# A change to a kernel

A Trainium2 kernel in raw Bass. Each change is traced through the code before it is run; then its result is given, and at the end why.

## The inputs

From the reference program:

~~~python
D_MODEL = 1024
BATCH = 1
SEQ = 1024
DEPTH = 2
GRID_W = 64
CTX_LEN = 256
N_MIXERS = 2
D_RNN = 1024
RG_HEADS = 8
RG_BLOCK = D_RNN // RG_HEADS
RG_CONV = 4
RG_C = 8.0
POOL_WINDOWS = (2, 4, 8, 16)
N_POOL_GROUPS = len(POOL_WINDOWS)
POOL_GROUP = D_MODEL // N_POOL_GROUPS
D_FF = 3 * D_MODEL
FFN_CONV = 3
N_MOD = 6
N_RG_LAYERS = (DEPTH + 1) // 2
N_POOL_LAYERS = DEPTH // 2
EPS = 1e-6
kernel_name = "hybrid_rglru_pool_dit_trunk"
_drawn_inputs = setup_inputs
def setup_inputs(seed: int = 0) -> dict:
    key = jax.random.key(seed)
    ks = iter(jax.random.split(key, 32))
    f32 = jnp.float32
    def nrm(shape, scale):
        return jax.random.normal(next(ks), shape, f32) * scale
    a0 = jax.random.uniform(next(ks), (N_RG_LAYERS, 2, D_RNN), f32, 0.9, 0.999)
    return {
        "x": nrm((BATCH, SEQ, D_MODEL), 1.0),
        "c": nrm((BATCH, D_MODEL), 1.0),
        "ctx": nrm((BATCH, CTX_LEN, D_MODEL), 1.0),
        "c_ctx": nrm((D_MODEL,), 1.0),
        "ada_w": nrm((DEPTH, D_MODEL, N_MOD * D_MODEL), 0.5 * D_MODEL ** -0.5),
        "ada_b": nrm((DEPTH, N_MOD * D_MODEL), 0.01),
        "norm_pre_mix": 1.0 + nrm((DEPTH, D_MODEL), 0.05),
        "norm_post_mix": 1.0 + nrm((DEPTH, D_MODEL), 0.05),
        "norm_pre_ffn": 1.0 + nrm((DEPTH, D_MODEL), 0.05),
        "norm_post_ffn": 1.0 + nrm((DEPTH, D_MODEL), 0.05),
        "rg_w_in": nrm((N_RG_LAYERS, D_MODEL, 2 * D_RNN), D_MODEL ** -0.5),
        "rg_conv_w": nrm((N_RG_LAYERS, RG_CONV, D_RNN), RG_CONV ** -0.5),
        "rg_conv_b": nrm((N_RG_LAYERS, D_RNN), 0.01),
        "rg_gate_a_w": nrm((N_RG_LAYERS, 2, RG_HEADS, RG_BLOCK, RG_BLOCK), RG_BLOCK ** -0.5),
        "rg_gate_a_b": nrm((N_RG_LAYERS, 2, D_RNN), 0.01),
        "rg_gate_x_w": nrm((N_RG_LAYERS, 2, RG_HEADS, RG_BLOCK, RG_BLOCK), RG_BLOCK ** -0.5),
        "rg_gate_x_b": nrm((N_RG_LAYERS, 2, D_RNN), 0.01),
        "rg_lambda": jnp.log(a0) - jnp.log1p(-a0),
        "rg_w_out": nrm((N_RG_LAYERS, D_RNN, D_MODEL), D_RNN ** -0.5),
        "pool_w": nrm((N_POOL_LAYERS, N_POOL_GROUPS, POOL_GROUP, POOL_GROUP), POOL_GROUP ** -0.5),
        "pool_b": nrm((N_POOL_LAYERS, D_MODEL), 0.01),
        "pool_scale": 1.0 + nrm((N_POOL_LAYERS, D_MODEL), 0.1),
        "ffn_w_up": nrm((DEPTH, D_MODEL, 2 * D_FF), D_MODEL ** -0.5),
        "ffn_conv_w": nrm((DEPTH, FFN_CONV, D_FF), FFN_CONV ** -0.5),
        "ffn_conv_b": nrm((DEPTH, D_FF), 0.01),
        "ffn_w_down": nrm((DEPTH, D_FF, D_MODEL), D_FF ** -0.5),
    }
def setup_inputs(seed=0):
    import zlib
    import numpy as np
    out = dict(_drawn_inputs(seed))
    spreads = {}
    factors = {'ctx': 4.244,
     'norm_post_mix': 2.679,
     'norm_post_ffn': 2.917,
     'rg_conv_b': 6.093,
     'rg_gate_a_b': 39.289,
     'rg_gate_x_b': 23.543,
     'pool_b': 8.0,
     'ffn_conv_b': 8.0}
    for name, (base, spread) in spreads.items():
        noise = np.random.default_rng([zlib.crc32(name.encode()), seed]).standard_normal(out[name].shape)
        drawn = base * np.exp(spread * noise) if base else spread * noise
        out[name] = __import__('jax').numpy.asarray(drawn.astype(out[name].dtype))
    for name, factor in factors.items():
        out[name] = (out[name] * factor).astype(out[name].dtype)
    return out
~~~

## The kernel

This version passes the check below. Parts that the changes do not touch are left out, as marked.

~~~python
from contextlib import ExitStack
import concourse.bass as bass
from concourse import mybir
P = 128
D = 1024
T = 1024
NC_ = 256
KT = D // P
HF = 512
NH = 8
FJ = 3 * D // P
GW = 64
GR = T // GW
# ... lines 14 to 20 left out
for _name, _n in (("ada_b", 96), ("npre_mix", 16), ("npost_mix", 16), ("npre_ffn", 16), ("npost_ffn", 16),
                  ("rg_conv_w", 32), ("rg_conv_b", 8), ("gate_a_b", 16), ("gate_x_b", 16), ("lam", 16),
                  ("pool_b", 8), ("pool_scale", 8), ("ffn_conv_w", 144), ("ffn_conv_b", 48), ("cond", 16)):
    _COLS[_name] = _at
# ... lines 25 to 39 stand in the diff
        def sem(name):
            return top.enter_context(nc.semaphore(name))
        Y = sb("Y", [P, KT, T])
        slots = ("A", "B", "C")
        raw = {s: sb(f"raw{s}", [P, D]) for s in slots}
        W_hi = {s: sb(f"W{s}_hi", [P, D], F32R) for s in slots}
        W_lo = {s: sb(f"W{s}_lo", [P, D], F32R) for s in slots}
        S = [sb(f"S{i}", [P, T]) for i in range(2)]
# ... lines 48 to 56 left out
        ones = sb("ones", [P, P])
        eps = sb("eps", [P, 1])
        rms = sb("rms", [P, KT])
# ... lines 60 to 65 left out
        def overlay(*plan):
            with ExitStack() as scope:
                out = []
                for n, item in enumerate(plan):
                    if isinstance(item, tuple):
                        out.append(sb(*item, scope=scope))
                    else:
                        sb(f"gap_{plan[-1][0]}_{n}", [P, int(item * 256)], scope=scope)
            return out
        H_hi, H_lo = overlay(("H_hi", [P, KT, T], F32R), ("H_lo", [P, KT, T], F32R))
        ada_first, ctx_x, ctx_sq, diag_c = overlay(
            ("ada_first", [P, ADA0, D]), ("ctx_x", [P, KT, NC_]), ("ctx_sq", [P, KT, NC_]), ("diag_c", [P, 2, P]))
        rec, u, RA0, Hc_hi, Hc_lo, RA1, IB0, IB1, TH0, TH1, gw = overlay(
            64, ("rec", [P, TA + 3]), ("u", [P, TA]), ("RA0", [P, TA]), 1.25,
            ("Hc_hi", [P, KT, NC_], F32R), ("Hc_lo", [P, KT, NC_], F32R), ("RA1", [P, TA]),
            ("IB0", [P, TA]), ("IB1", [P, TA]), ("TH0", [P, TA]), ("TH1", [P, TA]), ("gw", [P, 4, P]))
        RA, IB, TH = (RA0, RA1), (IB0, IB1), (TH0, TH1)
        E0, E1, red = overlay(
            124, ("E0", [P, KT, P]), ("E1", [P, KT, P]), ("red", [P, 4, P]))
        E = (E0, E1)
        X, Ub, acc0, acc1, diag, F_hi, F_lo = overlay(
# ... lines 87 to 92 stand in the diff
            ("col_p", [P, GR, GW + 4]), ("row_p", [P, GR + 4, GW]), ("pt_p", [P, (GR + 3) * GW]))
        ps = top.enter_context(nc.psum_tensor("ps", [P, 8, 512], F32))
        AB01, AB23, AB45, AB67 = (ps[:, b:b + 2, :] for b in (0, 2, 4, 6))
        par_full, ctx_full, const_full = sem("par_full"), sem("ctx_full"), sem("const_full")
        x_full = [sem(f"x_full{q}") for q in range(4)]
        res_full = [sem(f"res_full{q}") for q in range(4)]
        ada_first_full = [sem(f"ada_first_full{q}") for q in range(4)]
        e_full = [sem(f"ada_full{i}") for i in range(2)]
        raw_full = {s: sem(f"raw_full_{s}") for s in slots}
        w_hi = {s: sem(f"w_hi_{s}") for s in slots}
        w_ready = {s: sem(f"w_ready_{s}") for s in slots}
        unit_done = {s: sem(f"unit_done_{s}") for s in "AB"}
# ... lines 105 to 108 left out
        ada_out, ada_added, coef_ready = sem("ada_out"), sem("ada_added"), sem("coef_ready")
# ... lines 110 to 116 left out
        h_ready = (sem("h_ready_even"), sem("h_ready_odd"))
        y_scaled, y_evac = sem("y_scaled"), sem("y_evac")
        x_new = (sem("x_new_even"), sem("x_new_odd"))
        rec_evac, conv_step, u_made = sem("rec_evac"), sem("conv_step"), sem("u_made")
        g_made, tanh_made, exp_made, sqrt_made = sem("g_made"), sem("tanh_made"), sem("exp_made"), sem("sqrt_made")
        mult_made, iu_made, b_made = sem("mult_made"), sem("iu_made"), sem("b_made")
        scan_ctx, scan_done, ysum_made, gy_made = sem("scan_ctx"), sem("scan_done"), sem("ysum_made"), sem("gy_made")
        u_evac, tap_done, conv_a, conv_done = sem("u_evac"), sem("tap_done"), sem("conv_a"), sem("conv_done")
        gelu_done, f_mul, f_hi, f_ready = sem("gelu_done"), sem("f_mul"), sem("f_hi"), sem("f_ready")
        d_done, d_added = sem("d_done"), sem("d_added")
        pads_ready, tile_affine = sem("pads_ready"), sem("tile_affine")
# ... lines 128 to 136 stand in the diff
            return par[:, bass.ds(c, w)]
        def flat(banks):
            return banks.rearrange("p a b -> p (a b)")
        def hs(h):
            return slice(h * HF, h * HF + HF)
# ... lines 142 to 144 left out
        POOL_TILES = {"p": (0, 1, 2, 3), "v": (4, 5, 6, 7)}
        POOL_GROUPS = (0, 2, 3, 1)
        POOL_OUT = tuple(2 * g + m for g in POOL_GROUPS for m in range(2))
        def last_odd_sum(dve, n, cols, count):
            dve.wait_ge(sq_made, 8 * n + 8 * count)
# ... lines 150 to 158 stand in the diff
            return w.bit_length() - 1
        def pool_steps(e, t):
            return sum(2 * window_stages(WINDOWS[k // 2]) + 1 for k in POOL_TILES[e][:t])
        def wait_new(eng, i, h, m):
            eng.wait_ge(x_new[m % 2], 8 * i + 4 * h + m // 2 + 1)
        @block.sync
        def _(sp_):
            def load_raw(s, n):
                if not (isinstance(n, int) and n == 0):
                    sp_.wait_ge(w_ready[s], n)
                sp_.dma_start(raw[s][:], {"A": wA, "B": wB, "C": wC}[s][n]).then_inc(raw_full[s], 16)
# ... lines 170 to 209 left out
            sp_.wait_ge(gy_made, NH)
            for q in range(4):
                load_x(q, X, res_full)
            load_raw("C", 0)
            for i in range(4):
                load_raw("A", NH + 2 + i)
                load_raw("B", NH + 2 + i)
# ... lines 217 to 229 stand in the diff
                with sp_.Fori(1, FJ - 2) as j:
                    ffn_loads(L, j)
# ... lines 232 to 245 stand in the diff
                    wait_new(sp_, 3, h, m)
                    sp_.dma_start(outT[:, m, hs(h)], X[:, m, hs(h)]).then_inc(out_done, 16)
            sp_.wait_ge(out_done, 16 * 2 * KT)
        @block.tensor
        def _(pe):
            def product(s, w_cols, pieces, first=True, last=True):
                for w, part in ((W_hi[s], 0), (W_hi[s], 1), (W_lo[s], 0)):
                    for out, hi, lo in pieces:
                        mm = pe.matmul(out, w[:, w_cols:w_cols + P], (hi, lo)[part],
                                       start=first and w is W_hi[s] and part == 0,
                                       stop=last and w is W_lo[s])
                return mm
            def piece(banks, hi, lo, k, h):
                return banks[:, h], hi[:, k, hs(h)], lo[:, k, hs(h)]
            def unit(s, n, banks):
                pe.wait_ge(w_ready[s], n + 1)
                for k in range(KT):
                    mm = product(s, k * P, [piece(banks, H_hi, H_lo, k, h) for h in range(2)], k == 0, k == KT - 1)
                mm.then_inc(unit_done[s], 1)
            def first_units(fill, units, h, context=None):
                for s, n, banks in units:
                    pe.wait_ge(w_ready[s], n + 1)
                    for k in range(KT):
# ... lines 269 to 272 left out
                        mm = product(s, k * P, pieces, k == 0, k == KT - 1)
                    if h == 1:
                        mm.then_inc(unit_done[s], 1)
            def ada_columns(n_red, n, out):
                pe.wait_ge(red_made, n_red)
                for i in range(n):
                    mm = pe.matmul(out[:, i:i + 1], red[:, i], ones[:, 0:1], start=True, stop=True)
                mm.then_inc(ada_out, 1)
            def square_sums(q, h):
                n = 2 * q + h
                pe.wait_ge(sum_even, 3 * n + 3)
                pe.wait_ge(sum_last, n + 1)
# ... lines 285 to 291 stand in the diff
                pe.wait_ge(diag_made, 2 * q + h + 1)
                pe.matmul(ps[:, rb_bank(q, h)], ones[:], diag[:, 4 * h:4 * h + 4], start=True, stop=True)\
                    .then_inc(rb_done, 1)
            def norm(q, h):
                square_sums(q, h)
                spread(q, h)
            pe.wait_ge(silu_done, 1)
            for n in range(ADA0):
                pe.wait_ge(ada_first_full[n // 4], 16)
                for k in range(KT):
                    mm = pe.matmul(ps[:, 2, 2 * n:2 * n + 2], ada_first[:, n, k * P:k * P + P], silu_c[:, k],
# ... lines 303 to 310 left out
            for t in range(2):
                for k in range(KT):
                    mm = pe.matmul(ps[:, 0, t:t + 1], ctx_sq[:, k, t * P:(t + 1) * P], ones[:, 0:1],
# ... lines 314 to 317 left out
            def head(hd, last=False):
# ... lines 319 to 325 left out
                for gi in range(4):
# ... lines 327 to 333 left out
                    for out, src in ((ps[:, b, 0:NC_], u[:, 0:NC_]), (ps[:, b + 1], u[:, LAT:LAT + HF]),
                                     (ps[:, b + 2], u[:, LAT + HF:TA])):
                        mm = pe.matmul(out, gw[:, gi], src, start=True, stop=True)
                    mm.then_inc(gate_done, 1)
                if not last:
# ... lines 339 to 341 left out
                    for k in range(KT):
                        pieces = [piece(ps[:, 1:3, :], H_hi, H_lo, k, h) for h in range(2)]
                        pieces.append((ps[:, 0, 0:NC_], Hc_hi[:, k], Hc_lo[:, k]))
                        mm = product(s, k * P, pieces, k == 0, k == KT - 1)
# ... lines 346 to 355 left out
            for ks in (range(KT - 1), range(KT - 1, KT)):
                for s, banks in (("A", AB01), ("B", AB23)):
                    pe.wait_ge(w_ready[s], NH + 1)
                    for k in ks:
                        wait_h(pe, 1, 0, k)
                        mm = product(s, k * P, [piece(banks, H_hi, H_lo, k, h) for h in range(2)],
                                     k == 0, k == KT - 1)
                    if KT - 1 in ks:
                        mm.then_inc(unit_done[s], 1)
            ada_columns(4 * NH, 4, ps[:, 4, 0:4])
            with pe.Fori(1, 4) as i:
                pe.wait_ge(y_evac, 2 * i - 1)
                unit("A", NH + i, AB01)
                pe.wait_ge(y_evac, 2 * i)
                unit("B", NH + i, AB23)
            pe.wait_ge(ada_added, NH + 1)
            norm(1, 0)
            norm(1, 1)
# ... lines 374 to 420 stand in the diff
                    norm(2 + 4 * L, h)
# ... lines 422 to 447 stand in the diff
        @block.scalar
        def _(act):
            A = act.activation
            def round_hi(s, n):
                act.wait_ge(raw_full[s], 16 * n + 16)
                if not (isinstance(n, int) and n == 0):
                    act.wait_ge(unit_done[s], n)
                A(W_hi[s][:], raw[s][:], ACT.Copy).then_inc(w_hi[s], 1)
            def round_down(L, j):
# ... lines 457 to 463 stand in the diff
                if p < 2:
                    dst = acc[p]
                    if q:
                        act.wait_ge(ssq_done, n - 1)
                else:
                    dst = S[p % 2]
                    if p >= 4:
                        act.wait_ge((sum_even, sum_odd)[p % 2], (3, 2)[p % 2] * n + p // 2 - 1)
                A(dst[:, hs(h)], src[:, hs(h)], ACT.Square).then_inc(sq_made, 1)
            def square_whole(q, p, src):
                if p < 2:
                    dst = acc[p]
                    act.wait_ge(ssq_done, 2 * q)
                else:
                    dst = S[p % 2]
                    if p >= 4:
                        act.wait_ge((sum_even, sum_odd)[p % 2], (6, 4)[p % 2] * q + 2 * (p // 2 - 1))
# ... lines 481 to 487 stand in the diff
                    act.wait_ge(x_scaled, 16 * i + 8 * h + k + 1)
                    c = 48 * L + 24 * ffn_part + k
                    if k % 2 == 0:
                        A(H_hi[:, k, hs(h)], Y[:, k, hs(h)], ACT.Identity, bias=M[:, c:c + 1]).then_inc(h_hi, 1)
                    else:
                        A(Y[:, k, hs(h)], Y[:, k, hs(h)], ACT.Identity, bias=M[:, c:c + 1]).then_inc(affine_made, 1)
                        act.wait_ge(affine_made, AFFINE_BASE[i] + 4 * h + k // 2 + 1)
                        A(H_hi[:, k, hs(h)], Y[:, k, hs(h)], ACT.Copy).then_inc(h_hi, 1)
# ... lines 496 to 560 left out
            for k in range(KT):
                act.wait_ge(gy_made, k + 1)
                A(H_hi[:, k], Y[:, k], ACT.Copy).then_inc(h_hi, 1)
            for m in range(KT):
                s, n = "AB"[m % 2], NH + m // 2
                act.wait_ge(unit_done[s], n + 1)
                A(Y[:, m], flat((AB01, AB23)[m % 2]), ACT.Copy).then_inc(y_evac, 1)
                round_hi(s, n + 1)
                act.wait_ge(y_evac, m + 1)
                square_whole(1, m, Y[:, m])
            round_down(0, 0)
            def squares_x(q, i, h, ms):
                for m in ms:
# ... lines 574 to 582 stand in the diff
                if fill is not None:
                    fill(0)
                squares_x(q + 1, i, 1, range(4, KT))
                norm_root(q + 1, 1)
# ... lines 587 to 590 left out
                fill_h(1 + 2 * L, L, 1, h)
# ... lines 592 to 626 stand in the diff
            def load_col(e, t):
                k, pad = POOL_TILES[e][t], {"p": 2, "v": 8}[e]
                dst = {"p": col_p, "v": col_v}[e][:, :, pad:pad + GW]
                if t == 0:
                    A(dst, Y[:, k].rearrange("p (r c) -> p r c", c=GW), ACT.Identity, bias=M[:, 48 + k:49 + k])\
                        .then_inc(col_loaded[e], 1)
                else:
                    act.wait_ge(tile_affine, k + 1)
                    act.wait_ge(pool_step[e], pool_steps(e, t - 1) + 1)
                    A(dst, Y[:, k].rearrange("p (r c) -> p r c", c=GW), ACT.Copy).then_inc(col_loaded[e], 1)
            act.wait_ge(coef_ready, 3)
            act.wait_ge(pads_ready, 1)
            for e in "pv":
                act.wait_ge(x_scaled, 32 + 8 + POOL_TILES[e][0] + 1)
                load_col(e, 0)
            for k in range(KT):
                act.wait_ge(x_scaled, 32 + 8 + k + 1)
# ... lines 644 to 672 stand in the diff
            pad, off, colg, row, pts, cnt = {
                "p": (2, 0, col_p, row_p, (pt_p, pt_p), S[0]), "v": (8, 1, col_v, row_v, (pt0, pt1), S[1])}[e]
            n = pool_steps(e, t)
            inner = row[:, pad:pad + GR, :]
            TT = eng.tensor_tensor
            eng.wait_ge(col_loaded[e], t + 1)
            if t:
                eng.wait_ge(diff_made[e], t)
            src = colg
            for stage in range(window_stages(w)):
                s = 2 << stage
                lo, hi = pad - (w - s) // 2, pad + GW + (w - s) // 2
# ... lines 685 to 697 left out
            for stage in range(window_stages(w)):
                s = 2 << stage
                lo, hi = pad - (w - s) // 2, pad + GR + (w - s) // 2
# ... lines 701 to 705 left out
                eng.wait_ge(pool_step[e], n)
                TT(nxt[:, (lo - nxt_at) * GW:(hi - nxt_at) * GW],
                   src[:, (lo - left - at) * GW:(hi - left - at) * GW],
                   src[:, (lo - right - at) * GW:(hi - right - at) * GW], ALU.add).then_inc(pool_step[e], 1)
                n += 1
                src, at = nxt, nxt_at
            own = src[:, (pad - at) * GW:(pad + GR - at) * GW]
            eng.wait_ge(pool_step[e], n)
            eng.wait_ge(cnt_full[e], 16 * (t // 2 + 1))
# ... lines 715 to 726 stand in the diff
            def lo_of_unit(s, n):
                pool.wait_ge(w_hi[s], n + 1)
                TT(W_lo[s][:], raw[s][:], W_hi[s][:].bitcast(F32), ALU.subtract).then_inc(w_ready[s], 1)
# ... lines 730 to 804 left out
            for k in range(KT):
                pool.wait_ge(h_hi, H_BASE[1] + k + 1)
                TT(H_lo[:, k], Y[:, k], H_hi[:, k].bitcast(F32), ALU.subtract).then_inc(h_ready[k % 2], 1)
            for m in range(KT):
                lo_of_unit("AB"[m % 2], NH + m // 2 + 1)
                if m in (3, 5):
                    odd_sum_whole(1, m)
            lo_of_unit("C", 0)
# ... lines 813 to 829 stand in the diff
                    ffn_step(L, j)
                ffn_step(L, FJ - 1)
# ... lines 832 to 838 left out
                pool.memset(grid[:], 0.0)
# ... lines 840 to 852 stand in the diff
            add_odd(3, 1, (1, 3, 5, 7))
        @block.vector
        def _(dve):
            TT, STT, TS = dve.tensor_tensor, dve.scalar_tensor_tensor, dve.tensor_scalar
            def even_sum(q, h, p):
# ... lines 858 to 861 left out
                TT(acc[0][:, hs(h)], acc[0][:, hs(h)], S[0][:, hs(h)], ALU.add).then_inc(sum_even, 1)
# ... lines 863 to 873 left out
            def norm_diagonal(q, h):
                n, c = 2 * q + h, slice(4 * h, 4 * h + 4)
                dve.wait_ge(rms_made, n + 1)
                dve.reciprocal(rstd[:, c], rms[:, c]).then_inc(rstd_made, 1)
                dve.wait_ge(rstd_made, n + 1)
                if q:
                    dve.wait_ge(rb_done, n - 1)
                TT(diag[:, c], ident[:].unsqueeze(1).to_broadcast([P, 4, P]),
                   rstd[:, c].unsqueeze(2).to_broadcast([P, 4, P]), ALU.mult).then_inc(diag_made, 1)
# ... lines 883 to 898 left out
            def scale_tiles(i, q, h, src, fill=True):
                dve.wait_ge(rb_done, 2 * q + h + 1)
                for k in range(KT + (4 if fill else 0)):
# ... lines 902 to 904 left out
                    if fill and k >= 4 and k % 2 == 0:
# ... lines 906 to 908 left out
                        STT(H_lo[:, e, hs(h)], Y[:, e, hs(h)], M[:, c:c + 1], H_hi[:, e, hs(h)].bitcast(F32),
                            ALU.add, ALU.subtract).then_inc(h_ready[0], 1)
            def gate_tiles(i, q, h, ms):
                dve.wait_ge(rb_done, 2 * q + h + 1)
                for m in ms:
                    STT(Y[:, m, hs(h)], Y[:, m, hs(h)], cG[:, i, m:m + 1], ps[:, rb_bank(q, h)],
                        ALU.mult, ALU.mult).then_inc(y_scaled, 1)
                    if m % 2:
                        if i == 0 and h == 0:
                            dve.wait_ge(res_full[m // 2], 16)
                        dve.wait_ge(y_scaled, 16 * i + 8 * h + m)
# ... lines 920 to 927 stand in the diff
                norm_diagonal(q + 1, 0)
                scale_tiles(i + 1, q + 1, 0, X, fill)
                gate_tiles(i, q, 1, range(4, KT))
                even_sums(q + 1, 1)
                norm_diagonal(q + 1, 1)
                scale_tiles(i + 1, q + 1, 1, X, fill)
            dve.wait_ge(softplus_step, 2)
            TS(sp[:, 2], sp[:, 1], 1.0, None, ALU.add).then_inc(softplus_step, 1)
            dve.wait_ge(softplus_step, 4)
            TS(sp[:, 4], sp[:, 2], -1.0, None, ALU.add).then_inc(softplus_step, 1)
# ... lines 938 to 1025 left out
            dve.wait_ge(ada_added, NH + 1)
# ... lines 1027 to 1029 left out
            even_sums_whole(1)
            dve.wait_ge(coef_ready, 2)
# ... lines 1032 to 1061 stand in the diff
                    .then_inc(conv_a, 1)
                dve.wait_ge(conv_a, c + 1)
                STT(S[0][:], Ub[:, 2:T + 2], col("ffn_conv_w", 72 * L + 48 + j), S[0][:], ALU.mult, ALU.add)\
                    .then_inc(conv_done, 1)
                if L == 0:
                    ada_sums(2 * NH + j, 0, NH + 1 + j)
# ... lines 1068 to 1082 stand in the diff
            coefs(2, 1, 0)
            coefs(3, 1, 1)
            gates(2, 1, 0)
            gates(3, 1, 1).then_inc(coef_ready, 1)
            dve.wait_ge(coef_ready, 3)
# ... lines 1088 to 1102 stand in the diff
    from concourse.bass_utils import run_bass_kernel_spmd as run
    a = {k: np.asarray(v) for k, v in inputs.items()}
    def channel_major(x):
        return np.ascontiguousarray(x.reshape(x.shape[0], -1, P).transpose(2, 1, 0))
# ... lines 1107 to 1110 left out
    par = np.concatenate([columns(a[n]) for n in (
        "ada_b", "norm_pre_mix", "norm_post_mix", "norm_pre_ffn", "norm_post_ffn", "rg_conv_w", "rg_conv_b",
        "rg_gate_a_b", "rg_gate_x_b", "rg_lambda", "pool_b", "pool_scale", "ffn_conv_w", "ffn_conv_b")]
        + [np.stack([columns(a["c"]), columns(a["c_ctx"])], axis=-1).reshape(P, 16)], axis=1)
    w_in, w_out = out_tiles(a["rg_w_in"][0]), out_tiles(a["rg_w_out"][0])
# ... lines 1116 to 1123 stand in the diff
    def reach(n, w):
        t = np.arange(n)
        return np.clip(t + w // 2, 0, n) - np.clip(t - w // 2, 0, n)
# ... lines 1127 to 1133 stand in the diff
    nc = bacc.Bacc("TRN2", target_bir_lowering=False, num_devices=1, dynamic_dma_scratch_size=1024)
    aps = [nc.dram_tensor(k, v.shape, F32, kind="ExternalInput").ap() for k, v in arrays.items()]
    out = nc.dram_tensor("outT", (P, KT, T), F32, kind="ExternalOutput").ap()
    build_trunk(nc, *aps, out)
    r = run(nc, [arrays], core_ids=[0])
    return r.results[0]["outT"].transpose(2, 1, 0).reshape(1, T, D)
~~~

## The check

Each version is built for the chip and then run in the instruction-level simulator with its race detector on. The run must end, and the outputs must be finite and agree with the reference within bounds. A version can fail by a data race, a semaphore race, a deadlock, NaN or inf, wrong values, a read of memory that it has not written, or a refusal by the build. The simulator fills memory that was never written with NaN and refuses most reads of bytes that still belong to an earlier tile.

## Change 1, to the kernel above

~~~diff
--- before.py
+++ after.py
@@ -25,15 +25,13 @@
     _at += _n
 NPAR = _at
 ADA0 = 16
-N_WOUT = NH
-N_FFN = (NH + 4, NH + 4 + FJ + 1)
-N_POOL = NH + 4 + FJ
+N_FFN = (NH + 4, NH + 4 + FJ)
 N_AB = N_FFN[1] + FJ
 F32 = mybir.dt.float32
 F32R = mybir.dt.float32r
 ALU = mybir.AluOpType
 ACT = mybir.ActivationFunctionType
-def build_trunk(nc, xT, ctxT, params, ada, wA, wB, wC, gatew, poolcnt, ident_in, outT):
+def build_trunk(nc, xT, ctxT, params, ada, wA, wB, wC, gatew, poolw, poolcnt, ident_in, outT):
     with ExitStack() as top:
         def sb(name, shape, dt=F32, scope=top):
             return scope.enter_context(nc.sbuf_tensor(name, shape, dt))
@@ -87,6 +85,7 @@
             64, ("X", [P, KT, T]), ("Ub", [P, T + 2]), ("acc0", [P, T]), ("acc1", [P, T]),
             ("diag", [P, KT, P]), ("F_hi", [P, T], F32R), ("F_lo", [P, T], F32R))
         acc = (acc0, acc1)
+        Df, pool_w = overlay(("Df", [P, KT, T]), ("pool_w", [P, 2, D]))
         col_v, row_v, pt0, pt1, col_p, row_p, pt_p = overlay(
             96, ("col_v", [P, GR, GW + 16]), ("row_v", [P, GR + 16, GW]),
             ("pt0", [P, (GR + 14) * GW]), ("pt1", [P, (GR + 14) * GW]),
@@ -128,9 +127,9 @@
         col_loaded = {e: sem(f"col_loaded_{e}") for e in "vp"}
         pool_step = {e: sem(f"pool_step_{e}") for e in "vp"}
         diff_made = {e: sem(f"diff_made_{e}") for e in "vp"}
-        diff_hi, diff_ready = {e: sem(f"diff_hi_{e}") for e in "vp"}, {e: sem(f"diff_ready_{e}") for e in "vp"}
+        last_mul, last_hi, last_ready = sem("last_f_mul"), sem("last_f_hi"), sem("last_f_ready")
         cnt_full = {e: sem(f"cnt_full_{e}") for e in "vp"}
-        pool_mm, out_done = sem("pool_mm"), sem("out_done")
+        poolw_full, pool_mm, out_done = sem("poolw_full"), sem("pool_mm"), sem("out_done")
         block = top.enter_context(nc.Block())
         def col(name, n=0, w=1):
             c = _COLS[name] + n
@@ -150,9 +149,9 @@
             dve.wait_ge(sum_odd, 2 * n + 2 * count)
             dve.tensor_tensor(acc[1][:, cols], acc[1][:, cols], S[1][:, cols], ALU.add).then_inc(sum_last, count)
         def ssq_bank(q, h):
-            return (0 if q in (3, 7) else 4) + h
+            return 2 if q in (3, 7) else 4 + h
         def rb_bank(q, h):
-            return (2 if q in (3, 7) else 6) + h
+            return 3 if q in (3, 7) and h == 0 else 6 + h
         def wait_h(eng, fill, h, k):
             eng.wait_ge(h_ready[k % 2], H_BASE[fill] // 2 + 4 * h + k // 2 + 1)
         def window_stages(w):
@@ -217,13 +216,14 @@
             def ffn_loads(L, j):
                 n, c = N_FFN[L] + j, FJ * L + j
                 static = isinstance(j, int)
-                if not static or n + 2 < N_AB:
+                more = not static or j < FJ - 1 and n + 2 < N_AB
+                if more:
                     load_raw("A", n + 2)
                 if L == 0 and not (static and j == FJ - 1):
                     load_pair(2 * NH + j + 1)
                 if not static or c + 1 < 2 * FJ:
                     load_raw("C", c + 1)
-                if not static or n + 2 < N_AB:
+                if more:
                     load_raw("B", n + 2)
             def ffn(L):
                 ffn_loads(L, 0)
@@ -232,14 +232,16 @@
                 ffn_loads(L, FJ - 2)
                 ffn_loads(L, FJ - 1)
             ffn(0)
+            sp_.wait_ge(unit_done["B"], N_FFN[1])
+            sp_.dma_start(pool_w[:], poolw.rearrange("u p c -> p u c")).then_inc(poolw_full, 16)
             sp_.wait_ge(ssq_done, 10)
             for i, (e, g) in enumerate((("p", 0), ("v", 2), ("p", 1), ("v", 3))):
                 if i >= 2:
                     sp_.wait_ge(diff_made[e], 2)
                 sp_.dma_start(S["pv".index(e)][:], poolcnt[g:g + 1, :].to_broadcast([P, T]))\
                    .then_inc(cnt_full[e], 16)
-            load_raw("A", N_POOL + 2)
-            load_raw("B", N_POOL + 2)
+            load_raw("A", N_FFN[1] + 1)
+            load_raw("B", N_FFN[1] + 1)
             ffn(1)
             for h in range(2):
                 for m in range(KT):
@@ -285,7 +287,7 @@
                 for t in range(4):
                     for a in range(2):
                         c = h * HF + t * P
-                        mm = pe.matmul(ps[:, ssq_bank(q, h), t:t + 1], acc[a][:, c:c + P], ones[:, 0:1],
+                        mm = pe.matmul(ps[:, ssq_bank(q, h), 4 * h + t:4 * h + t + 1], acc[a][:, c:c + P], ones[:, 0:1],
                                        start=a == 0, stop=a == 1)
                 mm.then_inc(ssq_done, 1)
             def spread(q, h):
@@ -374,47 +376,67 @@
             def down(L, j):
                 c = FJ * L + j
                 pe.wait_ge(w_ready["C"], c + 1)
-                pe.wait_ge(f_ready, c + 1)
+                pe.wait_ge(f_ready, c + 1 - L)
                 for m in range(KT):
                     if m < 2:
                         if not (isinstance(c, int) and c == 0):
-                            pe.wait_ge(d_added, 8 * c + 8 * L)
+                            pe.wait_ge(d_added, 8 * c)
                         if m == 0 and L == 0:
                             pe.wait_ge(ada_added, NH + 2 + j)
                     elif m == 2:
                         pe.wait_ge(u_evac, c + 2)
                     else:
-                        pe.wait_ge(d_added, 8 * c + 8 * L + m - 2)
+                        pe.wait_ge(d_added, 8 * c + m - 2)
                     b = (4, 6, 0)[m % 3]
                     product("C", m * P, [(ps[:, b + h], F_hi[:, hs(h)], F_lo[:, hs(h)]) for h in range(2)])\
                         .then_inc(d_done, 1)
             def down_last(L):
                 c = FJ * (L + 1) - 1
+                q = 3 + 4 * L
+                bank = (6, 7, 0, 1, 4, 5)
+                def half_tile(n, last):
+                    h, m = divmod(n, KT)
+                    s, hi, lo = ("B", W_hi["A"], W_lo["A"]) if last else ("C", F_hi, F_lo)
+                    return product(s, m * P, [(ps[:, bank[n % 6]], hi[:, hs(h)], lo[:, hs(h)])], not last, last)
+                pe.wait_ge(w_ready["C"], c)
+                pe.wait_ge(f_ready, c - L)
+                pe.wait_ge(d_added, 8 * (c - 1))
+                pe.wait_ge(u_evac, c + 1)
+                for n in range(6):
+                    if n == 4 and L == 0:
+                        pe.wait_ge(ada_added, NH + 1 + FJ)
+                    half_tile(n, False)
                 pe.wait_ge(w_ready["C"], c + 1)
-                pe.wait_ge(f_ready, c + 1)
-                pe.wait_ge(d_added, 8 * c + 8 * L)
-                if L == 0:
-                    pe.wait_ge(ada_added, NH + 1 + FJ)
-                for h in range(2):
-                    for m in range(KT):
-                        n = 8 * h + m
-                        if n >= 4:
-                            pe.wait_ge(d_added, 8 * c + 8 * L + n - 3)
-                        product("C", m * P, [(ps[:, 4 + n % 4], F_hi[:, hs(h)], F_lo[:, hs(h)])])\
-                            .then_inc(d_done, 1)
+                pe.wait_ge(last_ready, 2 * L + 1)
+                for n in range(6):
+                    half_tile(n, True).then_inc(d_done, 1)
+                for n in range(6, 2 * KT):
+                    if n == KT:
+                        pe.wait_ge(last_ready, 2 * L + 2)
+                    pe.wait_ge(d_added, 8 * (c - 1) + n - 5)
+                    half_tile(n, False)
+                    half_tile(n, True).then_inc(d_done, 1)
+                    if n == 10:
+                        square_sums(q, 0)
+                    if n == 13:
+                        spread(q, 0)
+                norm(q, 1)
             def ffn_step(L, j):
                 n, c = N_FFN[L] + j, FJ * L + j
-                if not (isinstance(j, int) and j == 0):
+                static = isinstance(j, int)
+                last = static and j == FJ - 1
+                if not (static and j == 0):
                     pe.wait_ge(u_evac, c)
-                    if not (isinstance(j, int) and j == 1):
-                        pe.wait_ge(d_added, 8 * c + 8 * L - 10)
+                    if not (static and j == 1):
+                        pe.wait_ge(d_added, 8 * c - 10)
                     unit("A", n, AB01)
-                    down(L, j - 1)
-                    pe.wait_ge(f_mul, c)
+                    if not last:
+                        down(L, j - 1)
+                    pe.wait_ge(f_mul, c - L)
                     unit("B", n, AB23)
                 if L == 0:
-                    if not (isinstance(j, int) and j == 0):
-                        pe.wait_ge(d_added, 8 * j - 1)
+                    if not (static and j == 0):
+                        pe.wait_ge(d_added, 8 * (j - 1 if last else j) - 1)
                     ada_columns(4 * NH + 2 * j + 2, 2, ps[:, 4, 0:2])
             def ffn(L):
                 for h in range(2):
@@ -422,26 +444,26 @@
                     first_units(2 + 2 * L, (("A", N_FFN[L], AB01), ("B", N_FFN[L], AB23)), h)
                 ffn_step(L, 0)
                 ffn_step(L, 1)
-                with pe.Fori(2, FJ) as j:
+                with pe.Fori(2, FJ - 1) as j:
                     ffn_step(L, j)
+                ffn_step(L, FJ - 1)
                 down_last(L)
-                norm(3 + 4 * L, 0)
-                norm(3 + 4 * L, 1)
             ffn(0)
             norm(4, 0)
             norm(4, 1)
+            pe.wait_ge(poolw_full, 16)
             for p, mt in enumerate(POOL_OUT):
                 g, m = divmod(mt, 2)
-                s, e = ("A", "p") if g < 2 else ("B", "v")
-                pe.wait_ge(w_ready[s], N_POOL + 1)
                 if p >= 2:
                     pe.wait_ge(y_evac, 8 + p - 1)
                 banks = (AB01, AB23)[p % 2]
-                pe.wait_ge(diff_ready[e], 2 * (g % 2) + 2)
+                pe.wait_ge(diff_made["pv"[g // 2]], 2 * (g % 2) + 2)
                 for k in range(2):
-                    mm = product(s, (g % 2) * 512 + k * 256 + m * P,
-                                 [piece(banks, H_hi, H_lo, 2 * g + k, h) for h in range(2)], k == 0, k == 1)
-                mm.then_inc(unit_done[s] if mt in (3, 7) else pool_mm, 1)
+                    c = (g % 2) * 512 + k * 256 + m * P
+                    for h in range(2):
+                        mm = pe.matmul(banks[:, h], pool_w[:, g // 2, c:c + P], Df[:, 2 * g + k, hs(h)],
+                                       start=k == 0, stop=k == 1)
+                mm.then_inc(pool_mm, 1)
             norm(5, 0)
             norm(5, 1)
             ffn(1)
@@ -457,7 +479,7 @@
                 c = FJ * L + j
                 act.wait_ge(raw_full["C"], 16 * c + 16)
                 if not (isinstance(c, int) and c == 0):
-                    act.wait_ge(d_done, 8 * c + 8 * L)
+                    act.wait_ge(d_done, 8 * c)
                 A(W_hi["C"][:], raw["C"][:], ACT.Copy).then_inc(w_hi["C"], 1)
             def square(q, h, p, src):
                 n = 2 * q + h
@@ -481,7 +503,7 @@
                 A(dst[:], src, ACT.Square).then_inc(sq_made, 2)
             def norm_root(q, h):
                 act.wait_ge(ssq_done, 2 * q + h + 1)
-                A(rms[:, 4 * h:4 * h + 4], ps[:, ssq_bank(q, h), 0:4], ACT.Sqrt, scale=1.0 / D,
+                A(rms[:, 4 * h:4 * h + 4], ps[:, ssq_bank(q, h), 4 * h:4 * h + 4], ACT.Sqrt, scale=1.0 / D,
                   bias=eps[:, 0:1]).then_inc(rms_made, 1)
             def fill_h(i, L, ffn_part, h):
                 for k in range(KT):
@@ -574,9 +596,11 @@
                     wait_new(act, i, h, m)
                     square(q, h, m, X[:, m])
             def next_stream(q, i, fill):
-                norm_root(q, 0)
+                if q != 3:
+                    norm_root(q, 0)
                 squares_x(q + 1, i, 0, range(4))
-                norm_root(q, 1)
+                if q != 3:
+                    norm_root(q, 1)
                 squares_x(q + 1, i, 0, range(4, KT))
                 norm_root(q + 1, 0)
                 squares_x(q + 1, i, 1, range(4))
@@ -592,35 +616,45 @@
             def ffn_step(L, j):
                 n, c = N_FFN[L] + j, FJ * L + j
                 static = isinstance(j, int)
-                last = static and n + 1 == N_AB
+                last = static and j == FJ - 1
                 act.wait_ge(unit_done["A"], n + 1)
                 if not (static and c == 0):
                     act.wait_ge(conv_done, c)
                 A(Ub[:, 1:T + 1], flat(AB01), ACT.Copy).then_inc(u_evac, 1)
                 act.wait_ge(u_evac, c + 1)
                 if not (static and c == 0):
-                    act.wait_ge(f_mul, c)
+                    act.wait_ge(f_mul, c - L)
                 A(S[0][:], Ub[:, 1:T + 1], ACT.Identity, scale=col("ffn_conv_w", 72 * L + 24 + j),
                   bias=col("ffn_conv_b", 24 * L + j)).then_inc(tap_done, 1)
                 if not last:
                     round_hi("A", n + 1)
                 act.wait_ge(conv_done, c + 1)
                 A(S[0][:], S[0][:], ACT.Gelu_apprx_tanh).then_inc(gelu_done, 1)
+                if last:
+                    act.wait_ge(unit_done["B"], n + 1)
+                    act.wait_ge(raw_full["C"], 16 * c + 16)
+                    A(W_hi["B"][:], raw["C"][:], ACT.Copy).then_inc(w_hi["C"], 1)
+                    for h in range(2):
+                        act.wait_ge(last_mul, 2 * L + h + 1)
+                        A(W_hi["A"][:, hs(h)], S[1][:, hs(h)], ACT.Copy).then_inc(last_hi, 1)
+                    return
                 if not (static and c == 0):
                     round_down(L, j)
-                act.wait_ge(f_mul, c + 1)
+                act.wait_ge(f_mul, c + 1 - L)
                 A(F_hi[:], S[1][:], ACT.Copy).then_inc(f_hi, 1)
-                if not last:
-                    round_hi("B", n + 1)
+                round_hi("B", n + 1)
             def ffn(L):
+                q = 3 + 4 * L
                 ffn_step(L, 0)
                 with act.Fori(1, FJ - 1) as j:
                     ffn_step(L, j)
                 ffn_step(L, FJ - 1)
-                for h in range(2):
-                    for m in range(KT):
-                        act.wait_ge(d_added, 8 * (FJ * (L + 1) - 1) + 8 * L + 8 * h + m + 1)
-                        square(3 + 4 * L, h, m, Y[:, m])
+                for n in range(2 * KT):
+                    act.wait_ge(d_added, 8 * (FJ * (L + 1) - 2) + n + 1)
+                    square(q, n // KT, n % KT, Y[:, n % KT])
+                    if n == 11:
+                        norm_root(q, 0)
+                norm_root(q, 1)
             next_stream(1, 0, lambda h: fill_ffn(0, h))
             ffn(0)
             next_stream(3, 1, None)
@@ -644,29 +678,25 @@
                 A(Y[:, k], Y[:, k], ACT.Identity, bias=M[:, 48 + k:49 + k]).then_inc(tile_affine, 1)
             for e in "pv":
                 load_col(e, 1)
-            for t in range(4):
+            for t in range(2, 4):
                 for e in "pv":
-                    act.wait_ge(diff_made[e], t + 1)
-                    k = POOL_TILES[e][t]
-                    A(H_hi[:, k], Y[:, k], ACT.Copy).then_inc(diff_hi[e], 1)
-                    if t + 2 < 4:
-                        load_col(e, t + 2)
+                    load_col(e, t)
+            for s in "AB":
+                act.wait_ge(d_done, 8 * FJ)
+                round_hi(s, N_FFN[1])
             for p, mt in enumerate(POOL_OUT):
-                if mt in (3, 7):
-                    act.wait_ge(unit_done["AB"[mt // 4]], N_POOL + 1)
-                else:
-                    act.wait_ge(pool_mm, sum(m not in (3, 7) for m in POOL_OUT[:p + 1]))
+                act.wait_ge(pool_mm, p + 1)
                 A(Y[:, mt], flat((AB01, AB23)[p % 2]), ACT.Identity, scale=col("pool_scale", mt),
                   bias=pbs[:, mt:mt + 1]).then_inc(y_evac, 1)
-                act.wait_ge(y_evac, 8 + p + 1)
-                square_whole(5, p, Y[:, mt])
-                if mt == 7:
-                    round_hi("B", N_FFN[1])
-            round_hi("A", N_FFN[1])
+                if p < 6:
+                    continue
+                for e in "pv":
+                    act.wait_ge(diff_made[e], 4)
+                for done in range(0 if p == 6 else p, p + 1):
+                    act.wait_ge(y_evac, 8 + done + 1)
+                    square_whole(5, done, Y[:, POOL_OUT[done]])
             next_stream(5, 2, lambda h: fill_ffn(1, h))
             ffn(1)
-            norm_root(7, 0)
-            norm_root(7, 1)
         def pool_tile(eng, e, t):
             k = POOL_TILES[e][t]
             w = WINDOWS[k // 2]
@@ -715,12 +745,7 @@
             TT(own, own, cnt[:], ALU.mult).then_inc(pool_step[e], 1)
             eng.wait_ge(pool_step[e], n + 1)
             eng.wait_ge(tile_affine, k + 1)
-            TT(Y[:, k], own, Y[:, k], ALU.subtract).then_inc(diff_made[e], 1)
-        def lo_of_diff(eng, e, t):
-            k = POOL_TILES[e][t]
-            eng.wait_ge(diff_hi[e], t + 1)
-            eng.tensor_tensor(H_lo[:, k], Y[:, k], H_hi[:, k].bitcast(F32), ALU.subtract)\
-               .then_inc(diff_ready[e], 1)
+            TT(Df[:, k], own, Y[:, k], ALU.subtract).then_inc(diff_made[e], 1)
         @block.gpsimd
         def _(pool):
             TT = pool.tensor_tensor
@@ -813,17 +838,21 @@
             def ffn_step(L, j):
                 n, c = N_FFN[L] + j, FJ * L + j
                 static = isinstance(j, int)
-                last = static and n + 1 == N_AB
+                last = static and j == FJ - 1
                 if not last:
                     lo_of_unit("A", n + 1)
                 if L == 0:
                     ada_products(2 * NH + j)
+                if last:
+                    pool.wait_ge(w_hi["C"], c + 1)
+                    TT(W_lo["B"][:], raw["C"][:], W_hi["B"][:].bitcast(F32), ALU.subtract)\
+                        .then_inc(w_ready["C"], 1)
+                    return
                 if not (static and c == 0):
                     lo_of_unit("C", c)
-                pool.wait_ge(f_hi, c + 1)
+                pool.wait_ge(f_hi, c + 1 - L)
                 TT(F_lo[:], S[1][:], F_hi[:].bitcast(F32), ALU.subtract).then_inc(f_ready, 1)
-                if not last:
-                    lo_of_unit("B", n + 1)
+                lo_of_unit("B", n + 1)
             def ffn(L):
                 ffn_step(L, 0)
                 with pool.Fori(1, FJ - 1) as j:
@@ -840,13 +869,11 @@
             pool.memset(row_v[:], 0.0).then_inc(pads_ready, 1)
             for t in range(4):
                 pool_tile(pool, "p", t)
-                if t:
-                    lo_of_diff(pool, "p", t - 1)
-            lo_of_diff(pool, "p", 3)
+                if t == 0:
+                    for s in "AB":
+                        lo_of_unit(s, N_FFN[1])
             for p in (3, 5):
                 odd_sum_whole(5, p)
-            lo_of_unit("B", N_FFN[1])
-            lo_of_unit("A", N_FFN[1])
             next_stream(5, 2, lambda h: fill_ffn(1, h))
             ffn(1)
             add_odd(3, 0, (1, 3, 5, 7))
@@ -920,8 +947,9 @@
                         TT(X[:, m - 1, hs(h)], X[:, m - 1, hs(h)], Y[:, m - 1, hs(h)], ALU.add)\
                             .then_inc(x_new[0], 1)
             def next_stream(q, i, fill):
-                norm_diagonal(q, 0)
-                gate_tiles(i, q, 0, range(KT))
+                if q != 3:
+                    norm_diagonal(q, 0)
+                    gate_tiles(i, q, 0, range(KT))
                 norm_diagonal(q, 1)
                 gate_tiles(i, q, 1, range(4))
                 even_sums(q + 1, 0)
@@ -1032,30 +1060,37 @@
             next_stream(1, 0, True)
             def add_down(L, j):
                 for m in range(KT):
-                    dve.wait_ge(d_done, 8 * (FJ * L + j) + 8 * L + m + 1)
+                    dve.wait_ge(d_done, 8 * (FJ * L + j) + m + 1)
                     b = (4, 6, 0)[m % 3]
                     if isinstance(j, int) and j == 0:
                         dve.tensor_copy(Y[:, m], flat(ps[:, b:b + 2, :])).then_inc(d_added, 1)
                     else:
                         TT(Y[:, m], Y[:, m], flat(ps[:, b:b + 2, :]), ALU.add).then_inc(d_added, 1)
             def add_down_last(L):
-                q = 3 + 4 * L
+                i, q = 1 + 2 * L, 3 + 4 * L
                 for n in range(2 * KT):
                     h, m = divmod(n, KT)
-                    dve.wait_ge(d_done, 8 * (FJ * (L + 1) - 1) + 8 * L + n + 1)
-                    TT(Y[:, m, hs(h)], Y[:, m, hs(h)], ps[:, 4 + n % 4], ALU.add).then_inc(d_added, 1)
+                    dve.wait_ge(d_done, 8 * (FJ * (L + 1) - 2) + n + 1)
+                    TT(Y[:, m, hs(h)], Y[:, m, hs(h)], ps[:, (6, 7, 0, 1, 4, 5)[n % 6]], ALU.add)\
+                        .then_inc(d_added, 1)
                     if n in (4, 6, 8):
                         even_sum(q, 0, n - 2)
-                    if n == 9:
+                    if n == 8:
                         last_odd_sum(dve, 2 * q, hs(0), 1)
+                    if n == 12:
+                        norm_diagonal(q, 0)
                     if n in (12, 14):
                         even_sum(q, 1, n - 10)
+                    if n == 14:
+                        gate_tiles(i, q, 0, range(2))
                 even_sum(q, 1, 6)
                 last_odd_sum(dve, 2 * q + 1, hs(1), 1)
+                gate_tiles(i, q, 0, range(2, KT))
             def ffn_step(L, j):
                 n, c = N_FFN[L] + j, FJ * L + j
                 at0 = isinstance(j, int) and j == 0
-                if not at0:
+                last = isinstance(j, int) and j == FJ - 1
+                if not at0 and not last:
                     add_down(L, j - 1)
                 dve.wait_ge(tap_done, c + 1)
                 STT(S[0][:], Ub[:, 0:T], col("ffn_conv_w", 72 * L + j), S[0][:], ALU.mult, ALU.add)\
@@ -1068,15 +1103,25 @@
                 dve.wait_ge(gelu_done, c + 1)
                 dve.wait_ge(unit_done["B"], n + 1)
                 if not (isinstance(c, int) and c == 0):
-                    dve.wait_ge(f_ready, c)
-                TT(S[1][:], S[0][:], flat(AB23), ALU.mult).then_inc(f_mul, 1)
+                    dve.wait_ge(f_ready, c - L)
+                if last:
+                    for h in range(2):
+                        TT(S[1][:, hs(h)], S[0][:, hs(h)], ps[:, 2 + h], ALU.mult).then_inc(last_mul, 1)
+                else:
+                    TT(S[1][:], S[0][:], flat(AB23), ALU.mult).then_inc(f_mul, 1)
                 if L == 0:
                     add_ada_bias(ps[:, 4, 0:2], 48 + 2 * j, 2, NH + 2 + j)
+                if last:
+                    for h in range(2):
+                        dve.wait_ge(last_hi, 2 * L + h + 1)
+                        TT(W_lo["A"][:, hs(h)], S[1][:, hs(h)], W_hi["A"][:, hs(h)].bitcast(F32),
+                           ALU.subtract).then_inc(last_ready, 1)
             def ffn(L):
                 ffn_step(L, 0)
                 ffn_step(L, 1)
-                with dve.Fori(2, FJ) as j:
+                with dve.Fori(2, FJ - 1) as j:
                     ffn_step(L, j)
+                ffn_step(L, FJ - 1)
                 add_down_last(L)
             ffn(0)
             dve.wait_ge(ada_added, NH + 1 + FJ)
@@ -1088,15 +1133,11 @@
             next_stream(3, 1, False)
             for t in range(4):
                 pool_tile(dve, "v", t)
-                if t:
-                    lo_of_diff(dve, "v", t - 1)
-            lo_of_diff(dve, "v", 3)
             even_sums_whole(5)
             next_stream(5, 2, True)
             ffn(1)
-            for h in range(2):
-                norm_diagonal(7, h)
-                gate_tiles(3, 7, h, range(KT))
+            norm_diagonal(7, 1)
+            gate_tiles(3, 7, 1, range(KT))
 def kernel(**inputs):
     import numpy as np
     import concourse.bacc as bacc
@@ -1116,8 +1157,8 @@
     up = [out_tiles(a["ffn_w_up"][i]) for i in range(2)]
     down = a["ffn_w_down"].reshape(2 * FJ, P, D)
     pool = a["pool_w"][0].reshape(2, 2, 2, P, 256).transpose(0, 3, 1, 2, 4).reshape(2, P, D)
-    slot_a = np.concatenate([w_in[NH:], w_out[0::2], up[0][:FJ], pool[0:1], up[1][:FJ]])
-    slot_b = np.concatenate([w_in[:NH], w_out[1::2], up[0][FJ:], pool[1:2], up[1][FJ:]])
+    slot_a = np.concatenate([w_in[NH:], w_out[0::2], up[0][:FJ], up[1][:FJ]])
+    slot_b = np.concatenate([w_in[:NH], w_out[1::2], up[0][FJ:], up[1][FJ:]])
     gw = np.stack([a["rg_gate_a_w"][0], a["rg_gate_x_w"][0]], axis=1)
     gw = gw.transpose(2, 3, 0, 1, 4).reshape(NH, P, 4, P)
     ada = np.concatenate([out_tiles(a["ada_w"][i]) for i in range(2)])
@@ -1127,7 +1168,7 @@
     cnt = np.stack([(1.0 / np.outer(reach(GR, w), reach(GW, w))).reshape(T) for w in WINDOWS]).astype(np.float32)
     arrays = {
         "xT": channel_major(a["x"][0]), "ctxT": channel_major(a["ctx"][0]), "params": par, "ada": ada,
-        "wA": slot_a, "wB": slot_b, "wC": down, "gatew": gw, "poolcnt": cnt,
+        "wA": slot_a, "wB": slot_b, "wC": down, "gatew": gw, "poolw": pool, "poolcnt": cnt,
         "ident_in": np.eye(P, dtype=np.float32),
     }
     arrays = {k: np.ascontiguousarray(v) for k, v in arrays.items()}
~~~

### Trace

1. The diff, hunk by hunk.
   - Constants: `N_FFN = (12, 36)`, `N_AB` = 60, `N_POOL` gone, new argument `poolw`.
   - Overlay: `Df` at 0..32 KiB (over `H_hi`), `pool_w` at 32..40 KiB (start of `H_lo`).
   - Semaphores: `last_mul`, `last_hi`, `last_ready`, `poolw_full` added; `diff_hi`, `diff_ready` removed.
   - PSUM: `ssq_bank` is bank 2 for q in (3, 7), columns now `4 * h + t`; `rb_bank` is 3 for their h = 0.
   - Sync: `more` guard, pool weight load, `load_raw` of A and B unit 37.
   - PE: `down`, `down_last`, `ffn_step` counts; the last two down products merge; pool product is plain fp32 from `Df`.
   - ACT: last step rounds `raw["C"]` into `W_hi["B"]` and the last product into `W_hi["A"]`; norm roots moved; the pool phase's `load_col` and `round_hi` reordered.
   - gpsimd: last step writes `W_lo["B"]`; pool phase calls `lo_of_unit` after tile 0.
   - DVE: `add_down_last`, the split product, `W_lo["A"]`, early gating.
   - Host: slot arrays lose the pool unit, `poolw` is passed.

2. Slot indices. `slot_a` holds 8 + 4 + 24 + 24 = 60 units. In `ffn_loads(0, 22)`, n = 34, so A and B unit 36 are loaded; j = 23 loads neither; unit 37 comes after the pool phase's count loads; `ffn_loads(1, 0)` loads 38. In L = 1, j = 21 loads 59 and j = 22 stops at `n + 2 < N_AB` (60 < 60 is false). The sequence is complete.

3. Down counts. `down` runs for j = 0..21, 176 increments of `d_done`, then `down_last` adds 16, giving 192 = 8 * FJ. DVE waits `8 * (FJ * (L + 1) - 2) + n + 1`, which is 177 for n = 0 and 192 for n = 15. `f_ready` and `f_mul` give 23 per layer; at L = 1, j = 0, `c + 1 - L` = 24 is the first increment of that layer. These agree.

4. Could borrowed slots be overwritten while read? `W_hi["A"]` is written after `act.wait_ge(unit_done["A"], n + 1)`, `W_hi["B"]` after `unit_done["B"]`. gpsimd writes `W_lo["B"]` after `w_hi["C"]` reaches c + 1, and DVE writes `W_lo["A"]` after `last_hi`; both waits carry the ACT waits with them. PE reads them after `w_ready["C"]` reaches c + 1 and `last_ready` reaches 2L + 1, then 2L + 2 at n = 8. `F_hi` is next written after `round_down(1, 0)` has waited for `d_done` 192. Closed.

5. Banks in `down_last`. Six half-tiles open in banks 6, 7, 0, 1, 4, 5. Bank 4 waits for `ada_added` = 33, banks 0 and 1 for `u_evac` c + 1. Tile n reuses the bank of n - 6 after `d_added` reaches 176 + n - 5 in L = 0. The Trainium skill's PSUM page says a `first_mm` clears bits over its whole bank and written quadrants; each open group here has its own bank. Sums go to bank 2 after the DVE reads of AB23, and the h = 1 sums follow `sum_last`, which DVE issues after waiting for the h = 0 `rms_made`. Columns 4..7 are read at the same place. No collision is found.

6. Does the interleaved norm lock? PE needs `sum_last` at n = 10; DVE gives it at n = 8. ACT's `norm_root(q, 0)` follows square 11, which needs `d_added` for n = 11; DVE waits for the root only after adding n = 12. PE spreads after tile 13, and DVE gates at n = 14. PE needs only d_added n - 5 there. It advances.

7. `pool_w` bytes: the load waits for `unit_done["B"]` = 36, when unit 35, the last reader of `H_lo`, is finished; `next_stream(3, 1, False)` fills no H. PE waits `poolw_full` 16. `Df` tiles are each written before `diff_made`, for which PE waits. Both operands of the matmul are fp32 in SBUF. Closed.

8. The pool phase on gpsimd:
   `pool_tile(pool, "p", t)` / `if t == 0:` / `for s in "AB": lo_of_unit(s, N_FFN[1])`.
   `lo_of_unit` begins `pool.wait_ge(w_hi[s], n + 1)`, so for A it needs `w_hi["A"]` = 37. What is its value by then? Step 22 of ffn(0) rounds unit 35, bringing it to 36; the last step returns without `round_hi`, and its write to `W_hi["A"]` increments `last_hi` instead. Increment 37 can come only from ACT's `round_hi(s, N_FFN[1])`.

9. Where does ACT issue that? The printed order is `load_col(e, 1)` for both engines, then `for t in range(2, 4): for e in "pv": load_col(e, t)`, then the `round_hi` loop. Inside `load_col("p", 2)` stands `act.wait_ge(pool_step[e], pool_steps(e, t - 1) + 1)`, that is `pool_steps("p", 1) + 1`. Tile 0 has window 2, `window_stages` = 1, and 2 * 1 + 1 = 3 steps. ACT therefore waits for `pool_step["p"]` >= 4.

10. Can tile 0 itself reach 4? Some lines of the column loop are left out, but the counts on both sides fix its total. Each stage adds one, the count multiply adds one, `eng.wait_ge(pool_step[e], n + 1)` expects 3, and tile 1 starts its own `n` at `pool_steps("p", 1)` = 3. Increment 4 is tile 1's first column step, issued by gpsimd after both `lo_of_unit` calls.

11. Could another engine or an earlier ACT line break this? `pool_step["p"]` is incremented only by the engine running the "p" tiles, gpsimd. The earlier `load_col("p", 1)` needs only value 1, so tile 0 finishes and the arrangement is reached. gpsimd then stops on `w_hi["A"]` 37, while ACT stops on `pool_step["p"]` 4. Both sit in their own in-order streams, so neither can pass its wait. The cycle is the same on any schedule. DVE then runs out of `col_loaded["v"]` for tile 2, and PE stops on `diff_made["p"]`.

12. Remaining place: from p = 6 on, the pool evacuation waits for `diff_made` = 4 on both sides before squares reuse `S`, which would be sound once reached. It is not reached. The one fault found is the cycle between gpsimd's early `lo_of_unit("A", 36)` and ACT's late `round_hi("A", 36)`; it is certain, and no race was found in the printed lines before it. The forecast is a hang in the pool phase.

Verdict before the run: it deadlocks (chance of passing: 3 in 100).

### Result

The version deadlocked.

~~~text
DeadlockException: Deadlock detected!
simulate(): machine quiescent with 40 timeline(s) still parked — deadlock:
  core 0 I-2065: parked on SemWait { wait: SyncWait { sync_type: semaphore, id: 200, ant_name: Some("diff_made_p"), wait_mode: sem_ge_imm, wait_value: Some(2), wait_reg: None }, receive_overhead_ns: 29 }
  core 0 I-255: parked on SemWait { wait: SyncWait { sync_type: semaphore, id: 200, ant_name: Some("diff_made_p"), wait_mode: sem_ge_imm, wait_value: Some(2), wait_reg: None }, receive_overhead_ns: 0 }
  core 0 I-3535: parked on SemWait { wait: SyncWait { sync_type: semaphore, id: 198, ant_name: Some("pool_step_p"), wait_mode: sem_ge_imm, wait_value: Some(4), wait_reg: None }, receive_overhead_ns: 8 }
[cut]
~~~

## Trying a fix

Steps 8 to 11 found this fault. I-3535, parked on `pool_step_p` 4, is ACT in `load_col("p", 2)`, ahead of the `round_hi` that gpsimd needs. The two waits on `diff_made_p` 2 follow from it. ACT must round both units before loading tile 2. The message is cut.

~~~diff
--- before.py
+++ after.py
@@ -679,10 +679,10 @@
             for e in "pv":
                 load_col(e, 1)
+            for s in "AB":
+                act.wait_ge(d_done, 8 * FJ)
+                round_hi(s, N_FFN[1])
             for t in range(2, 4):
                 for e in "pv":
                     load_col(e, t)
-            for s in "AB":
-                act.wait_ge(d_done, 8 * FJ)
-                round_hi(s, N_FFN[1])
             for p, mt in enumerate(POOL_OUT):
                 act.wait_ge(pool_mm, p + 1)
~~~

The rounding needs only `d_done` 192, `unit_done` 36 and the raw loads of unit 36, all supplied before tile 1 of the pool phase. `w_hi` then reaches 37, gpsimd leaves both `lo_of_unit` calls and takes `pool_step["p"]` to 4. No count or buffer changes. The remaining risk is a fault in the later pool squares or in ffn(1), which the hang hid; the printed waits there appear consistent, so passing is likely. Chance of passing: 85 in 100.

The patched version passed the check.

The run confirms that the hang is gone and that no second fault showed in the simulator; the patched version was not run on a chip. It cures the fault and keeps the early `lo_of_unit`. The copies of tiles 2 and 3 now queue behind two roundings. "ACT must round both units before loading tile 2" is too strong: `lo_of_unit` could instead move behind gpsimd's tile loop.

## Why change 1 failed

The deciding rule is in the code: an engine's stream cannot pass its own unmet wait, so two streams hang when each one's wait needs an increment that the other issues later. Before the change gpsimd reached `lo_of_unit` for the first units of `ffn(1)` only after all four of its pool tiles. A chip would hang too, since the cycle lies in the program's own semaphores; this was not run.

The trace in hindsight. The forecast was right. Steps 8 to 10 decided it, and step 11 named the wait on `diff_made["p"]`. The patched version has the same slot borrowing, banks and counts, and its pass supports the closings of steps 2 to 7 and 12 in the simulator. Step 10 worked around left-out column-loop lines by fixing the count from both sides; the awaited value agrees. The `w_hi["A"]` wait and the stop of DVE on `col_loaded["v"]` are not in the printed message, so those two rest on the code.

To carry over. When a wait or the increment that it needs is moved within an engine's stream, list the waits and increments of the engines involved in program order. Then follow each wait to the increment that meets it and to the waits that stand before that increment, and check that no such chain comes back to the wait where it began.
